# A change to a kernel

A Trainium2 kernel in Tile. Each change is traced through the code before it is run; then its result is given, and at the end why.

## The inputs

From the reference program:

~~~python
D_MODEL = 1024
BATCH = 1
SEQ = 128
DEPTH = 1
DEC_BATCH = 1
DEC_SEQ = 1024
PAST_LEN = 128
GRID_W = 64
HEAD_DIM = 64
N_HEADS_A = 8
N_KV_A = 2
N_HEADS_B = 8
N_KV_B = 2
WIDTH_A = N_HEADS_A * HEAD_DIM
WIDTH_B = N_HEADS_B * HEAD_DIM
MIX_WIDTH = WIDTH_A + WIDTH_B
KV_W_A = N_KV_A * HEAD_DIM
KV_W_B = N_KV_B * HEAD_DIM
SPLIT_SIZES = (WIDTH_A, KV_W_A, KV_W_A, WIDTH_A, WIDTH_B, KV_W_B, KV_W_B, WIDTH_B)
SPLIT_IDX = tuple(int(v) for v in np.cumsum(SPLIT_SIZES)[:-1])
IN_WIDTH = int(sum(SPLIT_SIZES))
Q_BLOCK = 128
WINDOW = 128
ROPE_THETA = 10000.0
EPS = 1e-6
NEG_INF = -1e30
kernel_name = "hybrid_parallel_gqa_window_diffusion_step"
_drawn_inputs = setup_inputs
def setup_inputs(seed: int = 0) -> dict:
    key = jax.random.key(seed)
    ks = jax.random.split(key, 20)
    f32 = jnp.float32
    nrm = lambda k, shape, s: jax.random.normal(k, shape, f32) * s
    return {
        "x_prompt": nrm(ks[0], (BATCH, SEQ, D_MODEL), 1.0),
        "x_sample": nrm(ks[1], (DEC_BATCH, DEC_SEQ, D_MODEL), 1.0),
        "cache_k_a": nrm(ks[2], (DEC_BATCH, DEPTH, PAST_LEN, N_KV_A, HEAD_DIM), 1.0),
        "cache_v_a": nrm(ks[3], (DEC_BATCH, DEPTH, PAST_LEN, N_KV_A, HEAD_DIM), 1.0),
        "cache_k_b": nrm(ks[4], (DEC_BATCH, DEPTH, PAST_LEN, N_KV_B, HEAD_DIM), 1.0),
        "cache_v_b": nrm(ks[5], (DEC_BATCH, DEPTH, PAST_LEN, N_KV_B, HEAD_DIM), 1.0),
        "c": nrm(ks[6], (DEC_BATCH, D_MODEL), 1.0),
        "c_ctx": nrm(ks[7], (D_MODEL,), 1.0),
        "w_mod": nrm(ks[8], (DEPTH, D_MODEL, 3 * D_MODEL), 0.02),
        "b_mod": nrm(ks[9], (DEPTH, 3 * D_MODEL), 0.02),
        "norm_gain": 1.0 + nrm(ks[10], (DEPTH, D_MODEL), 0.02),
        "w_in": nrm(ks[11], (DEPTH, D_MODEL, IN_WIDTH), D_MODEL ** -0.5),
        "qn_a": 1.0 + nrm(ks[12], (DEPTH, HEAD_DIM), 0.02),
        "kn_a": 1.0 + nrm(ks[13], (DEPTH, HEAD_DIM), 0.02),
        "qn_b": 1.0 + nrm(ks[14], (DEPTH, HEAD_DIM), 0.02),
        "kn_b": 1.0 + nrm(ks[15], (DEPTH, HEAD_DIM), 0.02),
        "sink_b": nrm(ks[16], (DEPTH, N_HEADS_B), 0.5),
        "w_out": nrm(ks[17], (DEPTH, MIX_WIDTH, D_MODEL), MIX_WIDTH ** -0.5),
    }
def setup_inputs(seed=0):
    import zlib
    import numpy as np
    out = dict(_drawn_inputs(seed))
    spreads = {}
    factors = {'cache_k_a': 8.0,
     'cache_v_a': 8.0,
     'cache_k_b': 7.668,
     'cache_v_b': 6.31,
     'norm_gain': 3.059,
     'qn_a': 8.0,
     'kn_a': 2.791,
     'qn_b': 8.0,
     'kn_b': 3.039,
     'sink_b': 8.0}
    for name, (base, spread) in spreads.items():
        noise = np.random.default_rng([zlib.crc32(name.encode()), seed]).standard_normal(out[name].shape)
        drawn = base * np.exp(spread * noise) if base else spread * noise
        out[name] = __import__('jax').numpy.asarray(drawn.astype(out[name].dtype))
    for name, factor in factors.items():
        out[name] = (out[name] * factor).astype(out[name].dtype)
    return out
~~~

## The kernel

This version passes the check below. Parts that the changes do not touch are left out, as marked.

~~~python
from contextlib import ExitStack
import numpy as np
import concourse.bass as bass
import concourse.tile as tile
from concourse import mybir
from concourse._compat import with_exitstack
F32 = mybir.dt.float32
F32R = mybir.dt.float32r
BF16 = mybir.dt.bfloat16
AF = mybir.ActivationFunctionType
ALU = mybir.AluOpType
AX = mybir.AxisListType
PSUM = bass.MemoryType.PSUM
DRAM = bass.MemoryType.DRAM
P = 128
D = 1024
KT = D // P
HD = 64
NT = 9
TOK = NT * P
NL = 8
GRID_W = 64
THETA = 10000.0
EPS = 1e-6
NEG = -1e30
CQ = {0: 0, 1: 1280}
CG = {0: 768, 1: 2048}
CKV = {0: 512, 1: 1792}
WRAW = 3
PROMPT_AT = 32
KS = (0, 1, 4, 5, 2, 3, 6, 7)
PL_DVE = (4,)
LAG = 3
LEAD = 4
EARLY = (0, 2)
LOADED = 4
NAT_AT = (0, 1, 2, 3)
NAT_FIRST = (0, 1, 2, 3)
MX_AT = (-4, -3, -2, -2, -1, 4, 5, 5, 7, 7, 8, 8)
MX_FIRST = (0, 1, 2, 2, 3, 4, 4, 5, 6, 6, 7, 8)
PH_DVE = 0
MX_END = 10
SPLIT_LAG = 2
WO_LATE = {12: 10, 13: 11, 11: 21, 14: 22, 15: 23}
LATE_RATE = 4
LATE_AT = (6, 7, 8, 9)
WO_STEPS = ((0, 4, 4), (1, 5, 5), (2, 6), (3, 7), (4, 8, 6), (5, 9), (6, 11), (7, 12, 10), (8, 13), (9, 14), (10, 16))
TURN = 2
PUT_LOW = 2
QUERY_AT = (0, 2, 3, 6)
PAD = 2
SECOND_FROM = 5
WARM = (8, 4)
LOADLEAD = 5
OUTRATE = 2.5
PADRATE = 3
POOL_LO = ("gb",)
NOG = 5
PES = 3
GATE_LATE = 2
END_AT = (1, 4, 6, 9)
PROMPT_END = (2, 4, 5, 7)
QTS = 5
PROMPT_LEAD = 4
EX_AT = (2, 2, 5)
ROWS_AT = (1, 1, 4, 6)
KV_ORDER = [0] + list(range(1, NT))
GATE_AT = (3, 7)
QUERY_LAST = (0, 1, 2, 4)
CACHE_AT = 8
VC_AT = 6
ONES_AT = 14
KEY_AT = (1, 3, 4)
KEY_TURN = 3
KEYS = 3
AHEAD = 3
THIRDS = [(0, 512), (512, 768), (768, TOK)]
GROUP = (1, 2, 4)
def place(t):
    return (t - 1) % NT
def in_order(tc, engines=None):
    last = {}
    for ins in tc.nc.cur_bb.bb.instructions:
        e = ins.engine
        if engines is not None and e not in engines:
            continue
        if e in last:
            tc.add_manual_dep(ins, last[e].name,
                              mybir.DependencyInfo(mybir.DependencyClass.NoSync, mybir.DependencyReason.DATA),
                              reason="in_order")
        last[e] = ins
@with_exitstack
def hybrid_step(ctx, tc, x_prompt, x_sample, cache_k_a, cache_v_a, cache_k_b, cache_v_b,
                cols, w_mod_ss, w_mod_g, b_mod, w_in, qn_a, kn_a, qn_b, kn_b, sink_b, w_out,
                k_ident, k_cos, k_sin, k_mask,
                y_prompt, y_sample, new_k_a, new_v_a, new_k_b, new_v_b):
    nc = tc.nc
    x_tile = [x_prompt[0]] + [x_sample[0, P * i : P * i + P, :] for i in range(NL)]
    y_tile = [y_prompt[0]] + [y_sample[0, P * i : P * i + P, :] for i in range(NL)]
    w_in, w_out = w_in[0], w_out[0]
    dram = ctx.enter_context(tc.tile_pool(name="dram", bufs=1, space=DRAM))
    q_dram = [[dram.tile([P, 1024], F32, name=f"qd{t}_{m}") for m in range(2)] for t in range(NT)]
    g_dram = dram.tile([16 * HD, TOK], F32, name="gd")
    gate_row = dram.tile([2, D], F32, name="gate_row")
    r_dram = [dram.tile([4, P], F32, name=f"rd{i}") for i in range(2 * NL)]
    agenda = {}
    now = [0]
    def later(n, f):
        agenda.setdefault(now[0] + n, []).append(f)
    def tick():
        now[0] += 1
        for f in agenda.pop(now[0], ()):
            f()
    ps = ctx.enter_context(tc.tile_pool(name="ps", bufs=1, space=PSUM))
    BANKS = {"A": 2, "B": 2, "C": 2, "D": 1, "E": 1}
    turn = {"mm": 0, "tr": 0}
    mm_tags = ["BAAB"]
    def bank(tag, name):
        return ps.tile([P, 512], F32, tag=tag, name=name, bufs=BANKS[tag])
    def bank_mm(name):
        turn["mm"] += 1
        return bank(mm_tags[0][turn["mm"] % len(mm_tags[0])], name)
    def bank_tr(name):
        turn["tr"] += 1
        return bank("DE"[turn["tr"] % 2], name)
    cst = ctx.enter_context(tc.tile_pool(name="cst", bufs=1))
    ident_r = cst.tile([P, P], F32R, name="ident_r")
    ident_b = cst.tile([P, P], BF16, name="ident_b")
    few = ctx.enter_context(tc.tile_pool(name="few", bufs=1, side="right"))
    sink = few.tile([P, 8], F32, name="sink")
    nsink = few.tile([P, 8], F32, name="nsink")
    mhalf = few.tile([P, 8], F32, name="mhalf")
    nc.vector.memset(mhalf, -0.5)
    m_nat = [few.tile([P, 4], F32R, name=f"m_nat{i}") for i in range(2)]
    diag = few.tile([4, 4], F32, name="diag")
    few.tile([P, 8], F32, name="pad0")
    def rsqrt_mean(pool, ss, n, width, name):
        ms = pool.tile([P, width], F32, tag="ms", name=f"ms_{name}")
        nc.vector.tensor_scalar(ms, ss, 1.0 / n, EPS, op0=ALU.mult, op1=ALU.add)
        r = pool.tile([P, width], F32, tag="rs", name=f"rs_{name}")
        nc.gpsimd.tensor_tensor(r, ms, mhalf[:, :width], op=ALU.pow)
        return r
    p1 = ExitStack()
    hp = ctx.enter_context(tc.tile_pool(name="hT", bufs=1))
    h_tile = {}
    for i, (a, b) in enumerate(THIRDS):
        for lo in range(2):
            for c in range(0, KT, GROUP[i]):
                h_tile[lo, i, c] = hp.tile([P, GROUP[i], b - a], F32R, tag=f"h{lo}{i}{c}", name=f"h{lo}_{i}_{c}")
    def h_at(lo, i, k, to):
        c = k - k % GROUP[i]
        return h_tile[lo, i, c][:, k - c, to]
    def third(ts):
        for i, (a, b) in enumerate(THIRDS):
            if a <= ts.start and ts.stop <= b:
                return i, slice(ts.start - a, ts.stop - a)
    sm = p1.enter_context(tc.tile_pool(name="sm", bufs=1))
    gain4 = sm.tile([P, 4, HD], F32, name="gain4")
    gsw4 = sm.tile([P, 4, HD], F32, name="gsw4")
    a_mod = sm.tile([P, KT, 2], F32, name="a_mod")
    b_col = sm.tile([P, KT, 2], F32, name="b_col")
    silc = sm.tile([P, 16], F32, name="silc")
    sm.tile([P, 16], F32, name="pad1")
    wrp = p1.enter_context(tc.tile_pool(name="wr", bufs=WRAW))
    wp = p1.enter_context(tc.tile_pool(name="w", bufs=8))
    class Weights:
        def __init__(self, cols, tag):
            self.pools = [(wrp, WRAW)] * KT
            self.cols, self.tag, self.hi, self.lo, self.raw = cols, tag, [], [], []
        def load(self):
            k = len(self.raw)
            if k == KT:
                return
            pool, bufs = self.pools[k]
            raw = pool.tile([P, 512], F32, tag="raw", name=f"raw{self.tag}_{k}", bufs=bufs)
            o = 0
            for c0, n in self.cols:
                nc.sync.dma_start(raw[:, o : o + n], w_in[P * k : P * k + P, c0 : c0 + n])
                o += n
            self.raw.append(raw)
        def load_all(self):
            for _ in range(sum(n for _, n in set(self.pools))):
                self.load()
        def split(self, eng=None):
            k = len(self.hi)
            h = wp.tile([P, 512], F32R, tag="whi", name=f"whi{self.tag}_{k}")
            l = wp.tile([P, 512], F32R, tag="wlo", name=f"wlo{self.tag}_{k}")
            nc.scalar.copy(h, self.raw[k])
            eng = eng or (nc.gpsimd if self.tag in POOL_LO and k % 2 else nc.vector)
            eng.tensor_tensor(l, self.raw[k], h, op=ALU.subtract)
            self.hi.append(h)
            self.lo.append(l)
            self.load()
    W_QA = Weights([(CQ[0], 512)], "qa")
    W_QB = Weights([(CQ[1], 512)], "qb")
    W_GA = Weights([(CG[0], 512)], "ga")
    W_KV = Weights([(CKV[0], 256), (CKV[1], 256)], "kv")
    W_GB = Weights([(CG[1], 512)], "gb")
    def project(out, w, t, k):
        i, tok = third(slice(P * place(t), P * place(t) + P))
        nc.tensor.matmul(out, h_at(0, i, k, tok), w.hi[k], start=(k == 0), stop=False)
        nc.tensor.matmul(out, h_at(0, i, k, tok), w.lo[k], start=False, stop=False)
        nc.tensor.matmul(out, h_at(1, i, k, tok), w.hi[k], start=False, stop=(k == KT - 1))
    def gate_products(out, w, ch, ts, k, first=True, last=True, part=None):
        cs = slice(P * ch, P * ch + P)
        if part != 1:
            gate_high(out, w, cs, ts, k, first)
        if part != 0:
            i, to = third(ts)
            nc.tensor.matmul(out, w.hi[k][:, cs], h_at(1, i, k, to), start=False, stop=(k == KT - 1 and last))
    def gate_high(out, w, cs, ts, k, first):
        i, to = third(ts)
        nc.tensor.matmul(out, w.hi[k][:, cs], h_at(0, i, k, to), start=(k == 0 and first), stop=False)
        nc.tensor.matmul(out, w.lo[k][:, cs], h_at(0, i, k, to), start=False, stop=False)
    beside = [0.0, 0.0, []]
    def block(out, mm, nxt, end):
        for half in range(2):
            tick()
            for k in range(4 * half, 4 * half + 4):
                mm(k)
                if end and k >= SPLIT_LAG:
                    nxt.split()
                beside[0] += beside[1]
                while beside[0] >= 1.0 and beside[2]:
                    beside[0] -= 1.0
                    beside[2].pop(0)()
        if end:
            for k in range(SPLIT_LAG):
                nxt.split()
    sg_tile = []
    def put_gates(pg, m, ch, ts):
        n = ts.stop - ts.start
        sg = sg_tile[-1](f"sg{m}_{ch}_{ts.start}")[:, 0:n]
        nc.scalar.activation(sg, pg, AF.Silu)
        r0 = 512 * m + P * ch
        (nc.scalar, nc.sync)[m].dma_start(g_dram[r0 : r0 + P, ts], sg)
    def put_pair(pg, ch):
        sg = sg_tile[-1](f"sgp{ch}")
        nc.scalar.activation(sg, pg, AF.Silu)
        nc.scalar.dma_start(g_dram[P * ch : P * ch + 2 * P, 512:768].rearrange("(c p) n -> p c n", p=P),
                            sg.rearrange("p (c n) -> p c n", c=2))
    def gates(w, m, nxt, thirds):
        pieces = [(ch, slice(a, b)) for a, b in thirds for ch in range(4)]
        for ch, ts in pieces:
            pg = bank_mm(f"pg{m}_{ch}_{ts.start}")[:, 0 : ts.stop - ts.start]
            block(pg, lambda k: gate_products(pg, w, ch, ts, k), nxt, nxt and (ch, ts) == pieces[-1])
            later(1, lambda pg=pg, ch=ch, ts=ts: put_gates(pg, m, ch, ts))
            yield
    FIRST = [1, 2, 3, 4, 5, 6]
    with tc.tile_pool(name="st", bufs=2, side="right") as st:
        ident = st.tile([P, P], F32, name="ident", bufs=1)
# ... lines 252 to 255 left out
        colt = st.tile([P, 48], F32, name="colt", bufs=1)
        nc.sync.dma_start(colt, cols)
        st.tile([P, 16], F32, name="pad3", bufs=1)
        wm = []
        def load_wm(j):
            w = st.tile([P, KT, 2, P], F32, tag="wm", name=f"wm{j}", bufs=3)
            for ks in (slice(0, 4), slice(4, 8)) if j == 0 else (slice(0, 8),):
                nc.sync.dma_start(w[:, ks], w_mod_ss[j][:, ks])
            wm.append(w)
        nc.scalar.activation(silc, colt[:, 0:16], AF.Silu)
        bsc1 = st.tile([P, 8], F32, name="bsc1", bufs=1)
        st.tile([P, 24], F32, name="pad4", bufs=1)
        nc.vector.tensor_scalar(bsc1, colt[:, 32:40], 1.0, None, op0=ALU.add)
        sil2 = silc.rearrange("p (c k) -> p k c", c=2)
        sil32 = st.tile([P, KT, 32], F32, name="sil32", bufs=1)
# ... lines 271 to 273 left out
        def modulate_rows(j):
            pm = pmod[j] = bank_tr(f"pm{j}")
            for k in range(KT):
                a = 32 * (k % 4)
                nc.tensor.matmul(pm[a : a + 32, 0:256], sil32[:, k, :], wm[j][:, k].rearrange("p s n -> p (s n)"),
                                 start=(k < 4), stop=(k >= 4), tile_position=(0, a))
            mrows[j] = st.tile([P, 256], F32, tag="mrows", name=f"mrows{j}")
            (nc.scalar.copy if j > 1 else nc.vector.tensor_copy)(mrows[j], pm[:, 0:256])
        def modulate(j):
            pm = pmod.pop(j)[:, 256:512]
            for s in range(2):
                cs = slice(P * s, P * s + P)
                nc.tensor.transpose(pm[:, cs], mrows[j][:, cs], ident)
            m4 = st.tile([P, 2, 2], F32, tag="m4", name=f"m4_{j}")
            nc.vector.tensor_reduce(m4, pm.rearrange("p (s g c) -> p s c g", s=2, c=32)[:, :, 0:2, :], axis=AX.X,
                                    op=ALU.add)
            nc.vector.tensor_scalar(a_mod[:, j, :], m4[:, 0], bsc1[:, j : j + 1], colt[:, 16 + j : 17 + j],
                                    op0=ALU.add, op1=ALU.mult)
            nc.vector.tensor_scalar(b_col[:, j, :], m4[:, 1], colt[:, 24 + j : 25 + j], None, op0=ALU.add)
        xn, rx, px = {}, {}, {}
        xT = st.tile([P, KT, TOK], F32, name="xT", bufs=1)
        def load_x(t):
            xn[t] = st.tile([P, D], F32, tag="xn", name=f"xn{t}", bufs=4)
            nc.sync.dma_start(xn[t], x_tile[t])
        def squares(t):
            sq = st.tile([P, D], BF16, tag="sq", name=f"sq{t}", bufs=1)
            ss = st.tile([P, 1], F32, tag="ss", name=f"ss{t}")
            nc.scalar.activation(sq, xn[t], AF.Square, accum_out=ss)
            ms = st.tile([P, 1], F32, tag="ms", name=f"msx{t}")
            nc.gpsimd.tensor_scalar(ms, ss, 1.0 / D, EPS, op0=ALU.mult, op1=ALU.add)
            rx[t] = st.tile([P, 1], F32, tag="rs", name=f"rsx{t}", bufs=4)
            nc.gpsimd.tensor_tensor(rx[t], ms, mhalf[:, 0:1], op=ALU.pow)
        def scaled(t):
            nc.vector.tensor_scalar(xn[t], xn[t], rx.pop(t), None, op0=ALU.mult)
        def turned_tile(t, tags, between=None):
            for c in range(2):
                if c and between:
                    between()
                px[t, c] = bank(tags[c], f"px{t}_{c}")
                for i in range(4):
                    k = 4 * c + i
                    nc.tensor.transpose(px[t, c][:, P * i : P * i + P], xn[t][:, P * k : P * k + P], ident)
        def keep(t, c, copy):
            at = slice(P * place(t), P * place(t) + P)
            copy(xT[:, 4 * c : 4 * c + 4, at], px.pop((t, c)).rearrange("p (k n) -> p k n", n=P))
        def modulated(j, t0, n, cond):
            w = P * n
            dst = slice(P * place(t0), P * place(t0) + w)
            i, to = third(dst)
            a, b = (x[:, j, cond : cond + 1] for x in (a_mod, b_col))
            hf = st.tile([P, 512], F32, tag="hf", name=f"hf{j}_{t0}", bufs=3)
            nc.scalar.activation(h_at(0, i, j, to), xT[:, j, dst], AF.Identity, scale=a, bias=b)
            nc.vector.tensor_scalar(hf[:, :w], xT[:, j, dst], a, b, op0=ALU.mult, op1=ALU.add)
            nc.gpsimd.tensor_tensor(h_at(1, i, j, to), hf[:, :w], h_at(0, i, j, to), op=ALU.subtract)
# ... lines 328 to 339 left out
        def warm(n):
            idle = bank("D", "idle")
            for _ in range(n):
                nc.tensor.matmul(idle, ident_b, ident_b.unsqueeze(1).to_broadcast([P, 4, P]), start=True, stop=True)
        second = [x for k in range(KT) for x in ((k, 7, 2, 0), (k, 0, 1, 1))]
        def first_gates(ch, k, part=None):
            gate_products(big[ch], W_GA, ch, slice(0, 512), k, part=part)
        def next_gates(ch, k):
            o = 256 * (ch % 2)
            gate_products(small[ch // 2][:, o : o + 256], W_GA, ch, slice(512, 768), k, ch % 2 == 0, ch % 2 == 1)
        def more():
            if second:
                modulated(*second.pop(0))
# ... lines 353 to 374 left out
        warm(WARM[1])
        big = [bank("AABB"[ch], f"pg0_{ch}_f") for ch in range(4)]
        sg_tile.append(lambda n: st.tile([P, 512], F32, tag="sg", name=n))
        rest = {3: 7, 4: 8, 5: 0}
        for j in range(1, KT + 2):
# ... lines 380 to 387 left out
            if j == 2:
                turned_tile(6, "CC")
                for c in range(2):
                    keep(6, c, copies[c])
                small = [bank("C", f"pg0_{ch}_s") for ch in (0, 2)]
                for k in range(2):
                    modulated(k, 5, 2, 0)
# ... lines 395 to 418 left out
            if j == 1:
                turned_tile(5, "DE")
                for c in range(2):
                    keep(5, c, copies[c])
            if j in rest:
                turned_tile(rest[j], "DE")
                for c in range(2):
                    keep(rest[j], c, copies[c])
# ... lines 427 to 433 left out
            if KT - 2 <= j < KT:
                raw = st.tile([P, KT, 2, P], F32, tag="wm", name=f"raw_qa{j}", bufs=3).rearrange(
# ... lines 436 to 446 left out
        for _ in gates(W_GA, 0, W_QA, THIRDS[2:]):
# ... lines 448 to 460 left out
    def rope_products(pool, qn, nh, tab_c, tab_s, t, name, bufs=2):
        cb = tab_c[:, t - 1, :].unsqueeze(1).to_broadcast([P, nh, HD])
        ra = pool.tile([P, nh, HD], F32, tag="ra", name=f"ra_{name}", bufs=bufs)
        nc.vector.tensor_tensor(ra, qn, cb, op=ALU.mult)
        rb = pool.tile([P, nh, HD], F32, tag="rb", name=f"rb_{name}", bufs=bufs)
        rv = rb.rearrange("p h (b s f) -> p h b s f", s=2, f=16)
        qv = qn.rearrange("p h (b s f) -> p h b s f", s=2, f=16)
        sv = tab_s[:, t - 1, :].rearrange("p (b s f) -> p b s f", s=2, f=16)
        for s in range(2):
            nc.vector.tensor_tensor(rv[:, :, :, s, :], qv[:, :, :, 1 - s, :],
                                    sv[:, :, s, :].unsqueeze(1).to_broadcast([P, nh, 2, 16]), op=ALU.mult)
        return ra, rb
    def rope_tables(pool, which, wait):
        out = []
        for n, src, g in (("tcos", k_cos, gain4), ("tsin", k_sin, gsw4)):
            tab = pool.tile([P, NL, HD], F32, name=f"{n}{which}", bufs=1)
            nc.sync.dma_start(tab, src)
            later(wait, lambda tab=tab, g=g: nc.vector.tensor_tensor(
                tab, tab, g[:, which, :].unsqueeze(1).to_broadcast([P, NL, HD]), op=ALU.mult))
            out.append(tab)
        return out
    with tc.tile_pool(name="qt", bufs=2, side="right") as qt:
        for w in (W_QB, W_KV):
            w.pools = [(qt, KT)] * KT
        sil32 = qt.tile([P, KT, 32], F32, name="sil32g", bufs=1)
# ... lines 486 to 488 left out
        def gate_sum(n, pg):
            for a in range(0, P, 32):
                nc.vector.tensor_tensor(bg[n], pg[a : a + 2], bg[n], op=ALU.add)
            nc.sync.dma_start(gate_row[:, 512 * n : 512 * n + 512], bg[n])
        def gate_rows(n):
            pg = bank_mm(f"pgate{n}")
            for k in range(KT):
                a = 32 * (k % 4)
                nc.tensor.matmul(pg[a : a + 32], sil32[:, k, :], wg[2 * n + k // 4][:, k % 4, :],
                                 start=(k < 4), stop=(k >= 4), tile_position=(0, a))
            later(1, lambda: gate_sum(n, pg))
        def load_wg(i):
            n, b = divmod(i, 2)
            wg.append(qt.tile([P, 4, 512], F32, tag="wg", name=f"wg{i}"))
            nc.sync.dma_start(wg[i], w_mod_g[512 * b : 512 * b + 512, 512 * n : 512 * n + 512].rearrange(
                "(k p) n -> p k n", p=P))
        def query(pq, m, t, tabs, n=1):
# ... lines 506 to 508 left out
            def squares():
                sq = qt.tile([P, 8, HD], F32, tag="sq", name=f"sq{nm}")
                nc.scalar.activation(sq, pqv, AF.Square)
                ss = qt.tile([P, 8], F32, tag="ss", name=f"ss{nm}")
                nc.vector.tensor_reduce(ss, sq, axis=AX.X, op=ALU.add)
                v["r"] = rsqrt_mean(qt, ss, HD, 8, nm)
            def scale():
                qn = qt.tile([P, 8, HD], F32, tag="qn", name=f"qn{nm}")
                nc.vector.tensor_tensor(qn, pqv, v["r"].unsqueeze(2).to_broadcast([P, 8, HD]), op=ALU.mult)
                v["qn"] = qn
                if t:
                    v["rot"] = rope_products(qt, qn, 8, *tabs[m], t, nm)
            def rotated():
                qf = qt.tile([P, 4, 2, HD], F32, tag="qf", name=f"qf{nm}", bufs=3)
                out = qf.rearrange("p h g d -> p g h d")
                pair = lambda a: a.rearrange("p (g h) d -> p g h d", g=2)
                if t:
                    nc.vector.tensor_tensor(out, *(pair(a) for a in v["rot"]), op=ALU.add)
                else:
                    nc.vector.tensor_tensor(
                        out, pair(v["qn"]), gain4[:, 2 * m, :].unsqueeze(1).unsqueeze(1).to_broadcast([P, 2, 4, HD]),
                        op=ALU.mult)
                v["qf"] = qf
            def turned():
                ptq = bank_tr(f"pt{nm}")
                for h in range(4):
                    nc.tensor.transpose(ptq[:, P * h : P * h + P], v["qf"][:, h].rearrange("p g d -> p (g d)"),
                                        ident_r.bitcast(F32))
                qo = [qt.tile([P, 512], F32R, tag=f"qo{i}", name=f"qo{i}{nm}") for i in range(2)]
                nc.scalar.copy(qo[0], ptq)
                put(qo[0], 0)
                later(1, lambda: low(ptq, qo))
            def low(ptq, qo):
                nc.vector.tensor_tensor(qo[1], ptq, qo[0], op=ALU.subtract)
                later(PUT_LOW, lambda: put(qo[1], 1))
            def put(part, i):
                for g in range(2):
                    nc.scalar.dma_start(q_dram[t][m][64 * i : 64 * i + 64, 512 * g : 512 * g + 512],
                                       part[64 * g : 64 * g + 64].bitcast(F32))
# ... lines 548 to 550 left out
        for m in range(2):
            w, nxt = ((W_QA, W_QB), (W_QB, W_KV))[m]
            ts = list(range(1, NT)) + [0]
            for t in ts:
# ... lines 555 to 557 left out
                if (m, t) in ((0, ts[-2]), (1, ts[GATE_AT[0]])):
# ... lines 559 to 561 left out
                    if n == 0:
                        bgt = qt.tile([34, 512], F32, name="bg", bufs=1)
# ... lines 564 to 572 left out
        vc = wrp.tile([P, 512], F32, tag="raw", name="vc")[:, 0:256].rearrange("p (m g d) -> p m g d", m=2, g=2)
# ... lines 574 to 583 left out
    kv = ctx.enter_context(tc.tile_pool(name="kv", bufs=1, side="right"))
    kha = kv.tile([P, 2, 9, P], F32R, name="kha")
    kla = kv.tile([68, 2, 9, P], F32R, name="kla")
    khb = kv.tile([P, 2, 12, P], F32R, name="khb")
    klb = kv.tile([P, 2, 12, P], F32R, name="klb")
    khp = kv.tile([P, 4, P], F32R, name="khp")
    klp = kv.tile([P, 4, P], F32R, name="klp")
    v_hi = kv.tile([P, 2, 20, 2, HD], F32R, name="v_hi")
    v_lo = kv.tile([P, 20, HD], F32R, name="v_lo")
    POS = [0, 2, 3, 5, 6, 8, 9, 11]
    def window(t):
        return (0 if t == 1 else POS[t - 2]), (12 if t == NL else POS[t] + 1)
    def split_values(src, j):
        nc.vector.tensor_tensor(v_lo[:, j : j + 2, :], src[:, 0], v_hi[:, 0, j : j + 2, 0, :], op=ALU.subtract)
        nc.vector.tensor_tensor(v_hi[:, 1, j : j + 2, 1, :], src[:, 1], v_hi[:, 1, j : j + 2, 0, :], op=ALU.subtract)
    with tc.tile_pool(name="kt", bufs=2) as kt:
        W_GB.pools[WRAW : WRAW + 2] = [(kt, 2)] * 2
        sg_tile.append(lambda n: kt.tile([P, 512], F32, tag="kh", name=n, bufs=KEYS))
# ... lines 602 to 609 left out
        for n, src in (("kcos", k_cos), ("ksin", k_sin)):
            tabs.append(kt.tile([P, NL, HD], F32, name=n, bufs=1))
            nc.sync.dma_start(tabs[-1], src)
        def two(a):
            return a.unsqueeze(2).to_broadcast([P, 4, 2, HD])
        def put_keys(k2, blk, idx, nm, n):
            def turned():
# ... lines 617 to 624 left out
                else:
# ... lines 626 to 632 left out
                    else:
                        at = POS[blk - 1]
                        nc.scalar.copy(khb[:, :, at, :], p4[:, 2:4])
                        low.append((klb[:, :, at, :], p4[:, 2:4], khb[:, :, at, :]))
                later(1, lambda: [nc.vector.tensor_tensor(*a, op=ALU.subtract) for a in low])
            later(n + KEY_TURN, turned)
        def put_values(src, t):
            j = 2 * t if t else 18
            nc.scalar.copy(v_hi[:, :, j : j + 2, 0, :], src)
            later(1, lambda: split_values(src, j))
        def key(pk, t, idx):
# ... lines 644 to 646 left out
            def squares():
                sq = kt.tile([P, 2, 2, HD], F32, tag="sq", name=f"sq{nm}", bufs=1)
                nc.scalar.activation(sq, pkv[:, :, 0], AF.Square)
                ss = kt.tile([P, 4], F32, tag="ss", name=f"ss{nm}")
                nc.vector.tensor_reduce(ss, sq.rearrange("p m g d -> p (m g) d"), axis=AX.X, op=ALU.add)
                v["r"] = rsqrt_mean(kt, ss, HD, 4, nm)
                put_values(pkv[:, :, 1], t)
                if t == 0:
                    vn = kt.tile([P, 4, HD], F32, name="vn", bufs=1).rearrange("p (m g) d -> p m g d", m=2)
                    nc.scalar.copy(vn, pkv[:, :, 1])
                    for m in range(2):
                        nc.sync.dma_start((new_v_a, new_v_b)[m][0, 0], vn[:, m])
            def scale():
                kn = kt.tile([P, 4, HD], F32, tag="kn", name=f"kn{nm}", bufs=1)
                for m in range(2):
                    for g in range(2):
                        i = 2 * m + g
                        nc.vector.scalar_tensor_tensor(kn[:, i], pkv[:, m, 0, g], v["r"][:, i : i + 1],
                                                       gain4[:, 2 * m + 1, :], op0=ALU.mult, op1=ALU.mult)
                v["kn"] = kn
                if t:
                    v["rot"] = rope_products(kt, kn, 4, *tabs, t, nm, 1)
            def final():
                k2 = kt.tile([P, 4, 2, HD], F32, tag="kh", name=f"k2{nm}", bufs=KEYS)
                if t:
                    nc.vector.tensor_tensor(k2, *(two(a) for a in v["rot"]), op=ALU.add)
                else:
                    nc.vector.tensor_copy(k2, two(v["kn"]))
                    for m in range(2):
                        nc.sync.dma_start((new_k_a, new_k_b)[m][0, 0], k2[:, 2 * m : 2 * m + 2, 0])
                put_keys(k2, t if t else -1, idx, nm, 0)
                tick_now()
            for d, f in zip(KEY_AT, (squares, scale, final)):
                later(d, f)
        def tick_now():
            for f in agenda.pop(now[0], ()):
                f()
        def cached():
            k2 = kt.tile([P, 4, 2, HD], F32, tag="kh", name="k2c", bufs=KEYS)
            nc.scalar.copy(k2, two(kc))
            put_keys(k2, 0, 0, "c", 0)
            tick_now()
# ... lines 689 to 702 left out
        later(1, lambda: sg_tile.append(lambda n: wrp.tile([P, 512], F32, tag="raw", name=n)))
        mm_tags[0] = "BC"
        for _ in range(4):
            next(gb)
    qs = ctx.enter_context(tc.tile_pool(name="qs", bufs=2, side="right"))
    qs.tile([P, 8], F32, name="pad2", bufs=1)
    qp = ctx.enter_context(tc.tile_pool(name="qp", bufs=2, side="right"))
    units = [(t, m, g) for t in range(1, NT) for g in range(2) for m in range(2)]
    units[PROMPT_AT:PROMPT_AT] = [(0, m, g) for g in range(2) for m in range(2)]
    NU = len(units)
# ... lines 713 to 715 left out
    def u_load(i):
        t, m, g = units[i]
        more = i % QTS > 3
        qt_ = (qp2[0] if more else qp).tile([P, 512], F32R, tag="qt", name=f"qt{i}", bufs=QTS - 4 if more else 4)
        nc.sync.dma_start(qt_.bitcast(F32), q_dram[t][m][:, 512 * g : 512 * g + 512])
        qtile[i] = qt_
    def max_items(i):
        t, m, g = units[i]
        out = []
        def item(h, b):
            if h == 0 and b == 0:
                mxtile[i] = qs.tile([P, 4, 3], F32, tag="mx", name=f"mx{i}", bufs=3)
            mx = mxtile[i]
            lhs = qtile[i][:, P * h : P * h + P]
            pm = bank("A", f"pmx{i}_{h}_{b}")
            if t == 0:
                for h in range(4):
                    hs = slice(P * h, P * h + P)
                    nc.tensor.matmul(pm[:, hs], qtile[i][:, hs], khp[:, g, :], start=True, stop=True)
                nc.vector.tensor_reduce(mx[:, :, 0], pm.rearrange("p (h n) -> p h n", h=4), axis=AX.X, op=ALU.max)
            else:
                nc.tensor.matmul(pm[:, 0:384], lhs, kha[:, g, 3 * b : 3 * b + 3, :], start=True, stop=True)
                nc.vector.tensor_reduce(mx[:, h, b : b + 1], pm[:, 0:384], axis=AX.X, op=ALU.max)
        def finish():
            qb_ = qp.tile([68, 512], F32R, tag="qb", name=f"qb{i}", bufs=2)
            nc.sync.dma_start(qb_[0:64, :].bitcast(F32), q_dram[t][m][0:64, 512 * g : 512 * g + 512])
            qbtile[i] = qb_
            mx = mxtile.pop(i)
            mn = m_nat[i // 2 % 2]
            if t > 0:
                m4 = qs.tile([P, 4], F32, tag="m4", name=f"m4{i}", bufs=3)
                nc.vector.tensor_reduce(m4, mx, axis=AX.X, op=ALU.max)
            else:
                m4 = mx[:, :, 0]
            nc.vector.tensor_scalar(mn, m4, -1.0, None, op0=ALU.mult)
            later(TURN, transpose)
        def transpose():
            pt = bank("A", f"ptm{i}")
            nc.tensor.transpose(pt[0:4, 0:P].bitcast(F32R), m_nat[i // 2 % 2], ident_r)
            nc.vector.tensor_tensor(qbtile[i][64:68, :].rearrange("p (h n) -> p h n", h=4),
                                    pt[0:4, 0:P].unsqueeze(1).to_broadcast([4, 4, P]),
                                    diag.unsqueeze(2).to_broadcast([4, 4, P]), op=ALU.mult)
        for h in range(4 if t else 1):
            for b in range(3 if t > 0 else 1):
                out.append(lambda h=h, b=b: item(h, b))
        return out, finish
    def weight_items(i):
        t, m, g = units[i]
        v = {}
        def small(name):
            return qs.tile([P, 4], F32, tag=name, name=f"{name}{i}")
        def first(n):
            if t:
                penat[i] = qp2[0].tile([P, 4, 512], F32, tag="pen", name=f"pen{i}")[:, :, 0:n]
            else:
                penat[i] = w3.tile([P, 512], F32, tag="pe", name=f"pen{i}", bufs=PES).rearrange(
                    "p (h n) -> p h n", h=4)
            for x in ("nm", "sum", "ex", "inv"):
                v[x] = small(x)
        def exp(h, s, scale):
            nc.scalar.activation(penat[i][:, h], s, AF.Exp, bias=v["nm"][:, h : h + 1], scale=scale,
                                 accum_out=v["sum"][:, h : h + 1])
        def item(h):
# ... lines 779 to 782 left out
            lhs = qtile[i][:, P * h : P * h + P]
            s = bank("A", f"sn{i}_{h}")[:, 0:n]
            nc.tensor.matmul(s, lhs, khb[:, g, p0:p1_, :], start=True, stop=False)
            nc.tensor.matmul(s, lhs, klb[:, g, p0:p1_, :], start=False, stop=True)
# ... lines 787 to 790 left out
        def prompt():
            first(P)
            s = bank("A", f"sn{i}")
            for h in range(4):
                hs = slice(P * h, P * h + P)
                nc.tensor.matmul(s[:, hs], qtile[i][:, hs], khp[:, 2 + g, :], start=True, stop=False)
                nc.tensor.matmul(s[:, hs], qtile[i][:, hs], klp[:, 2 + g, :], start=False, stop=True)
            mx = small("mx4")
            nc.vector.tensor_reduce(mx, s.rearrange("p (h n) -> p h n", h=4), axis=AX.X, op=ALU.max)
            nc.vector.scalar_tensor_tensor(v["nm"], mx, -1.0, nsink[:, 4 * g : 4 * g + 4], op0=ALU.mult, op1=ALU.min)
            for h in range(4):
                exp(h, s[:, P * h : P * h + P], 1.0)
        def finish():
            nc.gpsimd.tensor_tensor(v["ex"], v["nm"], sink[:, 4 * g : 4 * g + 4], op=ALU.add)
            if t:
                later(EX_AT[0], sinks)
                later(EX_AT[1], total)
                later(EX_AT[2], divide)
            else:
                sinks()
                later(1, total)
                later(1, divide)
        def sinks():
            nc.scalar.activation(v["ex"], v["ex"], AF.Exp)
        def total():
            nc.gpsimd.tensor_tensor(v["sum"], v["sum"], v["ex"], op=ALU.add)
        def divide():
            nc.vector.reciprocal(v["inv"], v["sum"])
            if t == 0:
                for h in range(4):
                    nc.vector.tensor_scalar(penat[i][:, h], penat[i][:, h], v["inv"][:, h : h + 1], None, op0=ALU.mult)
                return
            later(ROWS_AT[0], turned)
            later(ROWS_AT[1], put)
            later(ROWS_AT[2], rows)
            later(ROWS_AT[3], lambda: nc.gpsimd.tensor_tensor(sgl[i], sgl[i], v["rows"], op=ALU.mult))
        def turned():
            v["pt"] = bank("A", f"pti{i}")[0:4, 0:P]
            nc.tensor.transpose(v["pt"], v["inv"], ident_r.bitcast(F32))
        def put():
            iv = spare[0:4, 512 : 512 + P]
            nc.scalar.copy(iv, v["pt"])
            nc.sync.dma_start(r_dram[i // 2], iv)
        def rows():
            v["rows"] = spare[:, 512:768].rearrange("p (c n) -> p c n", c=2)
            for s in range(2):
                nc.sync.dma_start(v["rows"][HD * s : HD * s + HD],
                                  r_dram[i // 2].rearrange("(c s) n -> s c n", s=2)[s : s + 1].to_broadcast([HD, 2, P]))
        return ([lambda h=h: item(h) for h in range(4)] if t else [prompt]), finish
    wo_raw, wo_parts, wo_big = {}, {}, {}
    STAGE = {0: (1, 0, 7), 1: (0, 0, 7), 2: (1, 0, 6), 3: (0, 0, 6), 4: (1, 0, 7), 5: (0, 0, 7), 6: (1, 0, 7),
             7: (0, 1, 6), 8: (1, 1, 6), 9: (1, 1, 4), 10: (0, 1, 6)}
    def h_slot(lo, i, c, name):
        t = hp.tile([P, GROUP[i], THIRDS[i][1] - THIRDS[i][0]], F32R, tag=f"h{lo}{i}{c}", name=name)
        return t.rearrange("p k n -> p (k n)")
    def load_wo(i, pool=None):
        n, k = divmod(i, KT)
        if i in STAGE:
            wo_raw[i] = h_slot(*STAGE[i], f"wraw{i}").bitcast(F32)
        else:
            wo_raw[i] = pool.tile([P, 512], F32, tag="yt", name=f"wraw{i}")
        nc.sync.dma_start(wo_raw[i], w_out[P * k : P * k + P, 512 * n : 512 * n + 512])
    def wo_place(lo, i):
        if i < 8:
            return h_slot(lo, 0, i, f"wo{lo}_{i}")
        if i < 12:
            return h_slot(lo, 1, 2 * (i - 8), f"wo{lo}_{i}")
        a, o = divmod(4 * lo + i - 12, 3)
        if a not in wo_big:
            wo_big[a] = h_slot(a // 2, 2, 4 * (a % 2), f"wo_big{a}")
        return wo_big[a][:, 512 * o : 512 * o + 512]
    def split_wo(i):
        raw = wo_raw.pop(i)
        hi, lo = (wo_place(j, i) for j in range(2))
        wo_parts[i] = hi, lo
        nc.vector.tensor_copy(hi, raw)
        (nc.gpsimd if i % 2 else nc.vector).tensor_tensor(lo, raw, hi, op=ALU.subtract)
    mask = qp.tile([P, 512], BF16, name="mask", bufs=1)
    mask32 = wrp.tile([P, 512], F32, tag="raw", name="mask32")
# ... lines 870 to 873 left out
    for i in EARLY:
        items, end = max_items(i)
        beside[2] += items + [end]
    beside[:2] = 0.0, (len(beside[2]) + 0.5) / 56
    def wo_step(i, *then):
        split_wo(i)
        for j in then:
            load_wo(j)
    for i in range(4):
        load_wo(i)
    for i, at, *then in WO_STEPS:
        later(at, lambda i=i, then=then: wo_step(i, *then))
    ogp = ctx.enter_context(tc.tile_pool(name="ogp", bufs=NOG, side="right"))
    kept = {}
    def keep(k):
        for lo, src in enumerate((W_GB.hi[k], W_GB.lo[k])):
            if k % 2 == 0:
                kept[lo, k // 2] = ogp.tile([P, 2, P], F32R, tag=("ogh", "ogl")[lo], name=f"kept{lo}_{k}")
            nc.scalar.copy(kept[lo, k // 2][:, k % 2], src[:, 384:512])
# ... lines 893 to 906 left out
    qp2.append(ctx.enter_context(tc.tile_pool(name="qp2", bufs=1, side="right")))
    w3 = ctx.enter_context(tc.tile_pool(name="w3", bufs=4, side="right"))
    spare, gate = None, None
    def open_spare():
        nonlocal spare, gate
        spare = h_slot(1, 2, 4, "spare").bitcast(F32)
        wo_big[2] = h_slot(1, 2, 0, "wo_big2")
        gate = spare[:, 0:512], wo_big[2].bitcast(F32)[:, 1024:1536]
        for n in range(2):
            nc.sync.dma_start(gate[n], gate_row[0:1, 512 * n : 512 * n + 512].to_broadcast([P, 512]))
    late_gate = []
    def late_product(w, x, k, n):
        if n == 8:
            open_spare()
        if n == 0:
            late_gate.append(bank("D", "pgl")[:, 0:384])
        nc.tensor.matmul(late_gate[0], kept[w, k // 2][:, k % 2], h_at(x, 2, k, slice(0, 384)), start=n == 0, stop=n == 23)
        if n == 23:
            for a, b, tag in ((0, 256, "ogh"), (256, 384, "ogl")):
                late_gate.append((a, b, ogp.tile([P, 2, P], F32, tag=tag, name=f"sg{tag}").rearrange("p c n -> p (c n)")))
    def late_exp():
        for a, b, sg in late_gate[1:]:
            nc.scalar.activation(sg[:, 0 : b - a], late_gate[0][:, a:b], AF.Exp, scale=-1.0)
    def late_quotient(n):
        a, b, sg = late_gate[1 + n // 2]
        o = P * (n % 2)
        nc.vector.tensor_scalar(sg[:, o : o + P], sg[:, o : o + P], 1.0, None, op0=ALU.add)
        nc.vector.reciprocal(sg[:, o : o + P], sg[:, o : o + P])
        nc.vector.tensor_tensor(sg[:, o : o + P], late_gate[0][:, a + o : a + o + P], sg[:, o : o + P], op=ALU.mult)
        if a + o + P == b:
            nc.sync.dma_start(g_dram[512 + 3 * P : 512 + 4 * P, 768 + a : 768 + b], sg[:, 0 : b - a])
    lateq = [(0, 1, k) for k in (4, 5, 6, 7, 0, 1, 2, 3)] + [(w, 0, k) for k in range(KT) for w in range(2)]
    lateq = [lambda n=n, a=a: late_product(*a, n) for n, a in enumerate(lateq)]
    w2 = ctx.enter_context(tc.tile_pool(name="w2", bufs=2, side="right"))
    def blocks(t, m, g):
        if t == 0:
            k = (khp[:, g, :], klp[0:68, g, :]) if m == 0 else 0
            return [(k, v_hi[:, m, 18 + g], v_lo[:, 18 + g, :])]
        if m == 0:
            return [((kha[:, g, b, :], kla[:, g, b, :]), v_hi[:, 0, 2 * b + g], v_lo[:, 2 * b + g, :]) for b in range(9)]
        p0, p1_ = window(t)
        at = {p: b + 1 for b, p in enumerate(POS)}
        return [(p - p0, v_hi[:, 1, 2 * at.get(p, 0) + g], None) for p in range(p0, p1_)]
    pvb, og = {}, {}
    nsl = [0]
    outq, held = [], [0]
    def load_gate(i):
        if i < NU:
            t, m, g = units[i]
            sgl[i] = w2.tile([P, 2, P], F32, tag="sgl", name=f"sgl{i}")
            h0 = HD * (8 * m + 4 * g)
            nc.sync.dma_start(
                sgl[i], g_dram[h0 : h0 + 4 * HD, P * place(t) : P * place(t) + P].rearrange("(c p) n -> p c n", p=P))
    def parts_tiles(i, b):
        return [w3.tile([P, 512], F32R, tag=n, name=f"{n}{i}_{b}") for n in ("ph", "pl")]
    def scores(i, b, blk):
        t, m, g = units[i]
        s = bank("B", f"st{i}_{b}")
        ph, pl = parts_tiles(i, b)
        if m == 1:
            o = P * blk[0]
            for h in range(4):
                nc.tensor.transpose(s[:, P * h : P * h + P], penat[i][:, h, o : o + P], ident_r.bitcast(F32))
            nc.scalar.copy(ph, s)
            later(1, lambda: nc.vector.tensor_tensor(pl, s, ph, op=ALU.subtract))
            return ph, pl
        kh, kl = blk[0]
        nc.tensor.matmul(s, kh, qtile[i], start=True, stop=False)
        nc.tensor.matmul(s, kl, qbtile[i], start=False, stop=True)
        pe = w3.tile([P, 512], F32, tag="pe", name=f"pe{i}_{b}", bufs=PES)
        nc.scalar.activation(pe, s, AF.Exp)
        if i == 0 and b < PH_DVE:
            nc.vector.tensor_copy(ph, pe)
        else:
            nc.scalar.copy(ph, pe)
        if b in PL_DVE:
            later(1, lambda: nc.vector.tensor_tensor(pl, pe, ph, op=ALU.subtract))
        else:
            nc.gpsimd.tensor_tensor(pl, pe, ph, op=ALU.subtract)
        return ph, pl
    def values(i, b, last, blk, ph, pl):
        t, m, g = units[i]
        _, vh, vl = blk
        if b == 0:
            pvb[i] = bank("C", f"pv{i}")
        pv = pvb[i]
        two = vh.rearrange("p s d -> p (s d)")
        nc.tensor.matmul(pv, two, ph, start=(b == 0), stop=False)
        if m == 0:
            nc.tensor.matmul(pv[0:64, :], vl, ph, start=False, stop=False)
        nc.tensor.matmul(pv, two, pl, start=False, stop=last)
        if not last:
            return
        v = {}
        def inverse():
            v["rs"] = w2.tile([64, 512], F32, tag="rs", name=f"rs{i}", bufs=1)
            if m == 1:
                nc.scalar.copy(v["rs"], pv[64:128, :])
                return
            nc.scalar.activation(v["rs"], pv[64:128, :], AF.Ln)
            nc.scalar.activation(v["rs"], v["rs"], AF.Exp, scale=-1.0)
        def gated():
            rs = v["rs"]
            o = 768 + 256 * (i % 3)
            of = spare[:, o : o + 256].rearrange("p (c n) -> p c n", c=2)
            pvv = pv[0:64, :].rearrange("p (c s n) -> p c s n", s=2, n=P)
            srv = rs.rearrange("p (c s n) -> p c s n", s=2, n=P)
            for s in range(2):
                nc.vector.tensor_tensor(of[64 * s : 64 * s + 64], pvv[:, :, s, :], srv[:, :, s, :],
                                        op=ALU.add if m else ALU.mult)
            nc.gpsimd.tensor_tensor(of, of, sgl.pop(i), op=ALU.mult)
            later(GATE_LATE, lambda: load_gate(i + 2))
            v["of"] = of
        def parts():
            while held[0] == NOG:
                outq.pop(0)()
            held[0] += 1
            oh = ogp.tile([P, 2, P], F32R, tag="ogh", name=f"ogh{i}")
            ol = ogp.tile([P, 2, P], F32R, tag="ogl", name=f"ogl{i}")
            nc.scalar.copy(oh, v["of"])
            og[t, 2 * m + g] = oh, ol
            later(1, lambda: nc.gpsimd.tensor_tensor(ol, v["of"], oh, op=ALU.subtract))
        ends = END_AT if t else PROMPT_END
        for n, f in zip(ends, (inverse, gated, parts)):
            later(n, f)
        if m == 1:
            later(ends[3], lambda: outq.extend(out_items(t, g)))
    po, yt, gt = {}, {}, {}
    def load_sum(t, n):
        hs = slice(512 * n, 512 * n + 512)
        yt[n] = w2.tile([P, 512], F32, tag="yt", name=f"yt{t}_{n}")
        nc.sync.dma_start(yt[n], x_tile[t][:, hs])
        gt[n] = gate[n]
        if t == 0:
            gt[n] = w3.tile([P, 512], F32, tag="pe", name=f"gt{n}", bufs=PES)
            nc.sync.dma_start(gt[n], gate_row[1:2, hs].to_broadcast([P, 512]))
    def out_items(t, g):
        last = t == units[-1][0]
        def mm(n, k, p):
            if k == KS[0] and p == 0:
                po[n] = bank("DE"[n], f"po{t}_{n}")
            if n == 0 and k == KS[4] and p == 0:
                for j in range(2):
                    load_sum(t, j)
            oh, ol = (a[:, k % 2, :] for a in og[t, k // 2])
            a, lo = ((oh, 0), (oh, 1), (ol, 0))[p]
            nc.tensor.matmul(po[n], a, wo_parts[KT * n + k][lo], start=(k == KS[0] and p == 0),
                             stop=(k == KS[-1] and p == 2))
            if n == 1 and k % 2 == 1 and p == 2:
                held[0] -= 1
            if k == KS[-1] and p == 2:
                for q in (slice(0, 256), slice(256, 512)) if last and n else (slice(0, 512),):
                    nc.vector.tensor_tensor(po[n][:, q], po[n][:, q], gt[n][:, q], op=ALU.mult)
                    nc.vector.tensor_tensor(yt[n][:, q], po[n][:, q], yt[n][:, q], op=ALU.add)
                    nc.sync.dma_start(y_tile[t][:, 512 * n + q.start : 512 * n + q.stop], yt[n][:, q])
        ks = KS[4 * g : 4 * g + 4]
        return [lambda n=n, k=k, p=p: mm(n, k, p)
                for kk in ((ks[:2], ks[2:]) if last else (ks,)) for n in range(2) for k in kk for p in range(3)]
    slots, start = [], []
    for i in range(NU):
        start.append(len(slots))
        bl = blocks(*units[i])
        slots += [(i, b, b == len(bl) - 1, blk) for b, blk in enumerate(bl)]
        slots += [None] * (PAD - len(bl))
    due = {}
    def put(s, f):
        due.setdefault(s, []).append(f)
    for i, (t, m, g) in enumerate(units):
        if i in EARLY:
            continue
        if m == 0:
            items, done = max_items(i)
            at, end = [start[i - 2] + a for a in (MX_AT if i > 2 else MX_FIRST)], start[i - 2] + MX_END
            if t == 0:
                end = start[i] - LEAD
                at = [end - 1]
        else:
            items, done = weight_items(i)
            at = [start[i - 1] + j for j in (NAT_AT if i > 1 else NAT_FIRST)] if t else [start[i] - PROMPT_LEAD]
            end = at[-1] + 1
        if i >= LOADED:
            first = max(start[i - QTS + 1] - 1, at[0] - LOADLEAD, 0)
            assert first < at[0] or first == 0, (i, first, at)
            put(first, lambda i=i: u_load(i))
        for s, f in zip(at, items):
            put(s, f)
        put(end, done)
    credit, live, late = 0.0, [], 0.0
    load_gate(0)
    load_gate(1)
    for s in range(len(slots) + LAG + PROMPT_END[3]):
        tick()
        if s < len(slots):
            live.append((slots[s], slots[s] and scores(slots[s][0], slots[s][1], slots[s][3])))
        for n, at in WO_LATE.items():
            if s == at:
                load_wo(n, w2)
                later(3, lambda n=n: split_wo(n))
        if s in LATE_AT:
            n = LATE_AT.index(s)
            late_quotient(n - 1) if n else late_exp()
        for f in due.get(s, ()):
            f()
        rate = OUTRATE if s < len(slots) and slots[s] else PADRATE
        credit = min(credit + rate, 6.0) if outq else 0.0
        while outq and credit >= 1.0:
            outq.pop(0)()
            credit -= 1.0
        late += LATE_RATE
        while lateq and late >= 1.0:
            lateq.pop(0)()
            late -= 1.0
        if s >= LAG and live:
            slot, parts = live.pop(0)
            if slot:
                values(*slot, *parts)
    for f in outq:
        f()
    in_order(tc)
def _consts():
    f = np.float32
    inv = (f(THETA) ** (-np.arange(16, dtype=f) / f(16))).astype(f)
    tok = np.arange(NL * P)
    row = (tok // GRID_W).astype(f)
    col = (tok % GRID_W).astype(f)
    ar, ac = row[:, None] * inv[None, :], col[:, None] * inv[None, :]
    ang = np.concatenate([ar, ar, ac, ac], axis=-1).astype(np.float64)
    sign = np.concatenate([-np.ones(16), np.ones(16)] * 2)
    lay = lambda a: np.ascontiguousarray(a.astype(f).reshape(NL, P, HD).transpose(1, 0, 2))
# ... lines 1136 to 1146 left out
def _layout(c, c_ctx, norm_gain, b_mod, w_mod):
    cols = np.concatenate([a.reshape(-1, P) for a in (c, c_ctx, norm_gain, b_mod)]).T
    w = w_mod[0].reshape(KT, P, 3, KT, P)
    ss = np.stack([w[:, :, 1], w[:, :, 0]], axis=2).transpose(3, 1, 0, 2, 4)
    return {"cols": cols, "w_mod_ss": ss, "w_mod_g": w_mod[0][:, 2 * D :]}
_INS = ["x_prompt", "x_sample", "cache_k_a", "cache_v_a", "cache_k_b", "cache_v_b", "cols", "w_mod_ss", "w_mod_g",
        "b_mod", "w_in", "qn_a", "kn_a", "qn_b", "kn_b", "sink_b", "w_out"]
_OUTS = [((1, 128, 1024), "float32"), ((1, 1024, 1024), "float32")] + [((1, 1, 128, 2, 64), "float32")] * 4
def kernel(**inputs):
# ... lines 1156 to 1165 left out
    for name, a in given.items():
        a = _np.ascontiguousarray(a)
        arrays[f"in_{name}_dram"] = a
        args.append(nc.dram_tensor(f"in_{name}_dram", a.shape, _mybir.dt.from_np(a.dtype), kind="ExternalInput").ap())
    for i, (shape, dtype) in enumerate(_OUTS):
        dt = _mybir.dt.from_np(_np.dtype(dtype))
        args.append(nc.dram_tensor(f"out_{i}_dram", shape, dt, kind="ExternalOutput").ap())
# ... lines 1173 to 1177 left out
~~~

## The check

Each version is built for the chip and then run in the instruction-level simulator with its race detector on. The run must end, and the outputs must be finite and agree with the reference within bounds. A version can fail by a data race, a semaphore race, a deadlock, NaN or inf, wrong values, a read of memory that it has not written, or a refusal by the build. The simulator fills memory that was never written with NaN and refuses most reads of bytes that still belong to an earlier tile. Tile gives a tile its slot at its first write; tiles of one tag take their slots in the order in which the code first writes them, while other ready work may be reordered; a deadlock over slots is found when the kernel is built.

## Change 1, to the kernel above

~~~diff
--- before.py
+++ after.py
@@ -39,11 +39,11 @@
 MX_AT = (-4, -3, -2, -2, -1, 4, 5, 5, 7, 7, 8, 8)
 MX_FIRST = (0, 1, 2, 2, 3, 4, 4, 5, 6, 6, 7, 8)
 PH_DVE = 0
-MX_END = 10
+MX_LEAD = 3
 SPLIT_LAG = 2
-WO_LATE = {12: 10, 13: 11, 11: 21, 14: 22, 15: 23}
-LATE_RATE = 4
-LATE_AT = (6, 7, 8, 9)
+WO_LATE = {12: 13, 13: 14, 11: 30, 14: 33, 15: 36}
+LATE_RATE = 8
+LATE_AT = (3, 4, 5, 6)
 WO_STEPS = ((0, 4, 4), (1, 5, 5), (2, 6), (3, 7), (4, 8, 6), (5, 9), (6, 11), (7, 12, 10), (8, 13), (9, 14), (10, 16))
 TURN = 2
 PUT_LOW = 2
@@ -62,6 +62,7 @@
 PROMPT_END = (2, 4, 5, 7)
 QTS = 5
 PROMPT_LEAD = 4
+VALUES_A = (33, 35)
 EX_AT = (2, 2, 5)
 ROWS_AT = (1, 1, 4, 6)
 KV_ORDER = [0] + list(range(1, NT))
@@ -988,7 +989,7 @@
         t, m, g = units[i]
         _, vh, vl = blk
         if b == 0:
-            pvb[i] = bank("C", f"pv{i}")
+            pvb[i] = bank("A" if i in VALUES_A else "C", f"pv{i}")
         pv = pvb[i]
         two = vh.rearrange("p s d -> p (s d)")
         nc.tensor.matmul(pv, two, ph, start=(b == 0), stop=False)
@@ -1044,7 +1045,7 @@
         last = t == units[-1][0]
         def mm(n, k, p):
             if k == KS[0] and p == 0:
-                po[n] = bank("DE"[n], f"po{t}_{n}")
+                po[n] = bank(("DB" if last else "DE")[n], f"po{t}_{n}")
             if n == 0 and k == KS[4] and p == 0:
                 for j in range(2):
                     load_sum(t, j)
@@ -1076,7 +1077,7 @@
             continue
         if m == 0:
             items, done = max_items(i)
-            at, end = [start[i - 2] + a for a in (MX_AT if i > 2 else MX_FIRST)], start[i - 2] + MX_END
+            at, end = [start[i - 2] + a for a in (MX_AT if i > 2 else MX_FIRST)], start[i] - MX_LEAD
             if t == 0:
                 end = start[i] - LEAD
                 at = [end - 1]
~~~

### Trace

1. The diff, in order.
 - `MX_END = 10` becomes `MX_LEAD = 3`, and the `end` of a row-max unit becomes `start[i] - MX_LEAD`. This touches tags `qb`, `mx`, `m_nat` and bank A.
 - `WO_LATE` moves the loads of w_out parts 12, 13, 11, 14, 15 to slots 13, 14, 30, 33, 36 (pool `w2`, tag `yt`).
 - `LATE_RATE` 8 and `LATE_AT` (3, 4, 5, 6) touch bank D, the `spare`/`wo_big2` slots and `lateq`.
 - `VALUES_A = (33, 35)` puts `pv33` and `pv35` in bank A.
 - `po[1]` of the last token tile goes to bank B instead of E.

2. Slot numbers. `units` lists t=1..8 with four units each; the prompt's four are inserted at 32, hence last. Block counts are 9 for m=0. For m=1, `window(1)` = (0, 3) gives 3, windows 2 to 7 give 4, and window 8 = (9, 12) gives 3. So `start` is 0, 9, 12, 21 for t=1, then 24, 33, 37, 46 for t=2, and 180, 189, 192, 201 for t=8. The prompt units start at 204, 206, 208, 210, each padded to 2, and `len(slots)` is 212. `values` runs at slot + LAG, that is slot + 3.

3. MX_LEAD. `EARLY` skips i=0 and 2.
 - For i=4, the items end at start[2]+8 = 20 and `end` is 24-3 = 21 (formerly 22).
 - For i=6, `end` is 34, as before. For i=30, start is 192 and `end` 189, with items up to start[28]+8 = 188.
 - Does the bias row arrive before its reader? `later(TURN, transpose)` fires at start-1, and `scores(i, 0, ...)` reads `qbtile[i]` at start.
 - `qb` has two buffers. Unit i-4's last read was emitted long before, so only i-2 is live. The prompt still overrides `end` with `start[i] - LEAD`. This closes.

4. Late gate products. `lateq` has 8 + 16 = 24 entries; at 8 per slot, n=0..7 run at s=0, 8..15 at s=1 and 16..23 at s=2.
 - `late_exp` at s=3 needs `late_gate[1:]`, appended at n=23 in s=2, so it is present.
 - `late_quotient(0..2)` at s=4, 5, 6 uses entries 1, 1, 2.
 - `open_spare` at n=8 (s=1) retakes `h124` and `h120`; their readers are n=0..3 and n=4..7, all emitted earlier. Products n≥8 read x=0 tiles only.
 - The first split into `wo_big` is part 12 at tick 16, after s=2. This closes.

5. `pv33`, `pv35` in bank A (two buffers). Could another A tile get stuck behind them?
 - The A tiles emitted last are `pti31` (tick 202), `sn33` (due at 202), `pmx34` (203), `ptm34` (tick 206) and `sn35` (due at 206).
 - `pv33` is first written at s=209 and `pv35` at s=211. `ptm34`'s DVE read and `sn35`'s max and exps are emitted at 206, so both slots free up, and no A tile follows. This closes.

6. `po[1]` in bank B. `out_items(0, 0)` is queued at tick 209+7 = 216. The last `scores` tile `st35` is written at s=210, and its DVE subtraction is emitted at tick 211. The PE write thus follows every score tile, and two buffers suffice. This closes.

7. WO_LATE, consumer side. Is any part used before it is split? `values(1)` ends on slot 11, at s=14, and `END_AT[3]` = 9 queues `out_items(1, 0)` at tick 23.
 - At 2.5 items per slot (2, 3, 2, 3, ...) its 24 items run from s=23 through s=32. The n=1 half uses parts 8, 9, 12, 13; part 12 comes at item 19, s=30, and it was split at tick 16.
 - Part 11 (n=1, k=3) belongs to `out_items(1, 1)`, after s=35, and is split at tick 33. No missing key arises.

8. WO_LATE, staging side. Parts 11 to 15 are not in `STAGE`, so `load_wo` takes `pool.tile([P, 512], F32, tag="yt", ...)` from `w2`, whose `bufs=2`. `load_sum` takes the same tag: `yt[n] = w2.tile([P, 512], F32, tag="yt", ...)`. Do the two users now interleave?
 - `values(3)` ends on slot 23, at s=26, so `out_items(1, 1)` is queued at tick 35. The queue has been empty since s=32, so s=35 adds credit 2.5 and pops two items.
 - The first has n=0, k=KS[4]=2, p=0, which runs `for j in range(2): load_sum(t, j)`. Both `yt1_0` and `yt1_1` are written at s=35.
 - First-write order of tag `yt`: wraw12 (13), wraw13 (14), wraw11 (30), wraw14 (33), yt1_0, yt1_1 (35), wraw15 (36).
 - In the old table wraw15 came at 23, twelve slots before `load_sum`.

9. Who frees a slot for wraw15? `yt1_0` takes wraw11's slot (split at tick 33), and `yt1_1` takes wraw14's (split at tick 36). Both slots are then held by the `yt1` pair.
 - `yt1_0` is last used by `nc.sync.dma_start(y_tile[t][:, ...], yt[n][:, q])`, emitted when k=KS[-1]=7, p=2, n=0: item 12. Items from s=35 go 2, 3, 2, 3, 2, so item 12 is emitted at s=39; `yt1_1`'s store comes later still.
 - wraw15's load, `nc.sync.dma_start(wo_raw[i], ...)`, is emitted at s=36 on the same sync queue. `in_order(tc)` chains every engine's instructions in code order, so the store cannot be issued ahead of the load.
 - The load needs the slot, the slot needs the store, and the store stands behind the load. That is a cycle.

10. Could an early pop break the cycle? `parts` pops `outq` only when `held[0] == NOG` (5). Units 0 to 3 increment it at 17, 20, 29, 32, while item 18 (s=30) and item 24 (s=32) of `out_items(1, 0)` decrement it. It stays below 5 and nothing is popped early.
 - The vector queue closes a second cycle. `later(3, ...)` runs `split_wo(15)` at tick 39, before s=39's items. Its `nc.vector.tensor_copy(hi, raw)` waits on wraw15 and stands ahead of the `yt[0]` multiply and add.

11. Weighing. The row-max lead, the late products and both bank moves close. The move of part 15 from slot 23 to 36, one slot after `load_sum` takes both `yt` buffers, makes a slot cycle that no schedule avoids: code order is fixed per engine, and a tag's first-write order is fixed too. The forecast is a deadlock over the `yt` slots, found when the kernel is built, before any value could go wrong.

Verdict before the run: it deadlocks (chance of passing: 3 in 100).

### Result

The version deadlocked.

~~~text
DeadlockException: Deadlock detected!
Tile wraw15_4163 (needed by I-4164, InstDMACopy from kernel.py::853) is waiting for a slot of tag 'yt' of pool 'w2' (bufs=2); all of that tag's slots are held by yt1_0_4137, yt1_1_4139.
Tile pmx8_1_2_4283 (needed by I-4284, InstMatmult from kernel.py::738) is waiting for a slot of tag 'A' of pool 'ps' (bufs=2); all of that tag's slots are held by sn7_2_4234, sn7_3_4257.
If the tiles on a line above must be live at the same time, raise bufs= for their tag or give some of them another tag.
  line 1174, in kernel: with _tile.TileContext(nc) as tc:
~~~

## Trying a fix

Step 9 found it: wraw15_4163 waits for tag 'yt', held by yt1_0_4137 and yt1_1_4139; pmx8_1_2_4283 likely stalls downstream. The fault is the `WO_LATE` entry 15: 36. Parts 14 and 15 must be staged and split before both sum tiles at slot 35; 11 may stay.

~~~diff
--- before.py
+++ after.py
@@ -42,5 +42,5 @@
 MX_LEAD = 3
 SPLIT_LAG = 2
-WO_LATE = {12: 13, 13: 14, 11: 30, 14: 33, 15: 36}
+WO_LATE = {12: 13, 13: 14, 11: 30, 14: 28, 15: 32}
 LATE_RATE = 8
 LATE_AT = (3, 4, 5, 6)
~~~

First writes of `yt` become wraw14 (28), wraw11 (30), wraw15 (32), then the two sum tiles (35). The splits fall at ticks 31, 33 and 35, so each slot's last reader is emitted before its next owner. The destinations are free after slot 2, and the consumers come after 35. The bank A line should vanish with the blocked vector queue. The remaining risk is a fault hidden in the early late products or the bank moves. Chance of passing: 88 in 100.

The patched version passed the check.

The run bears out the cause, and the bank A line went with it; it was not on a chip. Part of the code that makes and reads `sn7_2` and `sn7_3` is left out, so the way from the `yt` cycle to bank A is inferred. The patch cures the fault, giving up five slots of part 14's delay and four of part 15's. "Parts 14 and 15 must be" split first overstates: part 14's split at 36 did not keep `yt1_1` from its slot.

## Why change 1 failed

The rule is in the code: two buffers, first writes in code order, each engine chained by `in_order(tc)`. A tile may wait only for a release that does not itself stand behind that tile's first write. Before the change, `15: 23` split part 15 at tick 26, nine slots before `load_sum` at 35, so no staging load stood between the sum tiles and their stores.

On a chip. The build stops while the instructions are being ordered, so no program exists and nothing reaches a chip.

The trace in hindsight. The cause was reached; steps 8 and 9 decided it. Step 5 is false in one place: "`pv35` at s=211". Unit 35 starts at slot 210, so with LAG 3 it is first written at s=213; the bank A conclusion holds all the same, since 213 is still after the A tiles of 206. The row-max lead, the late products and both bank moves stand in the patched version, which settles the conclusions of steps 3 to 6 for this check.

To carry over. When loads that share a two-buffer tag with another user are moved later, list the tag's first writes in code order, and find each load that comes while the other user holds both buffers. None of these may stand ahead of the release that would free its slot, whether on its own in-order queue or through work on another queue that waits for the load.
